# A change to a kernel

A Trainium2 kernel in raw Bass. Each change is traced through the code before it is run; then its result is given, and at the end why.

## The inputs

From the reference program:

~~~python
D_MODEL = 2048
BATCH = 1
SEQ = 256
DEPTH = 1
HEAD_DIM = 64
N_Q_HEADS = 16
N_KV_HEADS = 4
ATTN_WIDTH = N_Q_HEADS * HEAD_DIM
KV_WIDTH = N_KV_HEADS * HEAD_DIM
WINDOW = 128
BLOCK = 128
RWKV_HEAD = 64
N_RWKV_HEADS = 16
RWKV_WIDTH = N_RWKV_HEADS * RWKV_HEAD
DECAY_LORA = 64
AAA_LORA = 64
MV_LORA = 32
GATE_LORA = 160
RWKV_GN_EPS = 64e-5
ATTN_COLS = ATTN_WIDTH + 2 * KV_WIDTH
SHIFT_WIDTH = 3 * RWKV_WIDTH + DECAY_LORA + AAA_LORA + GATE_LORA
IN_WIDTH = ATTN_COLS + SHIFT_WIDTH + 2 * D_MODEL
N_GROUPS = 4
EXPERTS_PER_GROUP = 8
N_EXPERTS = N_GROUPS * EXPERTS_PER_GROUP
TOP_K = 2
EXPERT_HIDDEN = D_MODEL // 4
MOE_BLOCK = 128
NORM_EPS = 1e-5
kernel_name = "hybrid_swa_rwkv7_hmoe"
~~~

The reference program's inputs, by name, type and shape:

~~~text
x: float32 [1, 256, 2048]
attn_norm_w: float32 [1, 2048]
w_in: float32 [1, 2048, 8992]
shift_mix: float32 [1, 3360]
attn_sinks: float32 [1, 16]
rwkv_w0: float32 [1, 1024]
rwkv_w_up: float32 [1, 64, 1024]
rwkv_a0: float32 [1, 1024]
rwkv_a_up: float32 [1, 64, 1024]
rwkv_g_up: float32 [1, 160, 1024]
rwkv_k_k: float32 [1, 1024]
rwkv_k_a: float32 [1, 1024]
rwkv_r_k: float32 [1, 16, 64]
rwkv_ln_w: float32 [1, 1024]
rwkv_ln_b: float32 [1, 1024]
vres_down: float32 [0, 2048, 32]
vres_mix: float32 [0, 32]
vres_up: float32 [0, 32, 1024]
vres_v0: float32 [0, 1024]
w_branch_a: float32 [1, 1024, 2048]
w_branch_b: float32 [1, 1024, 2048]
w_out: float32 [1, 2048, 2048]
ffn_norm_w: float32 [1, 2048]
router_group_w: float32 [1, 2048, 4]
router_group_b: float32 [1, 4]
router_expert_w: float32 [1, 2048, 32]
router_expert_b: float32 [1, 32]
expert_w_gate: float32 [1, 32, 2048, 512]
expert_w_up: float32 [1, 32, 2048, 512]
expert_w_down: float32 [1, 32, 512, 2048]
final_norm_w: float32 [2048]
~~~

## The kernel

This version passes the check below. Parts that the changes do not touch are left out, as marked.

~~~python
import concourse.bass as bass
from concourse import mybir
from contextlib import ExitStack
F32 = mybir.dt.float32
F32R = mybir.dt.float32r
I32 = mybir.dt.int32
ALU = mybir.AluOpType
ACT = mybir.ActivationFunctionType
AX = mybir.AxisListType
P = 128
TOK = 256
TT = TOK // P
D = 2048
KT = D // P
# ... lines 15 to 18 left out
HALVES = 2
# ... lines 20 to 30 left out
LORA_W = 2 * LORA + GLORA
GA0 = LORA0 + LORA_W
# ... lines 33 to 37 left out
SLOT = 4096
RING = 4
# ... lines 40 to 43 left out
_at = 0
for _name, _n in VEC_ROWS:
# ... lines 46 to 51 left out
_at = 0
for _name, _n in CONST_COLS:
# ... lines 54 to 56 left out
def constants():
# ... lines 58 to 73 left out
    lv = [(t < x) & (t // (2 * b) == x // (2 * b)) & (t // b != x // b) for b in (1, 2, 4, 8, 16, 32)]
# ... lines 75 to 101 left out
def hybrid_layer(nc, a, out):
    with ExitStack() as ctx:
# ... lines 104 to 106 left out
        def S(name):
            if name not in sems:
                sems[name] = ctx.enter_context(nc.semaphore(name))
            return sems[name]
        ring = sb("ring", [P, RING, SLOT])
# ... lines 112 to 130 left out
        ps = ctx.enter_context(nc.psum_tensor("ps", [P, 8, 512], F32))
        def over(stack, name, shape, dt=F32R):
            return stack.enter_context(nc.sbuf_tensor(name, shape, dt))
        with ExitStack() as early:
            over(early, "below_w", [P, 15104], F32)
            w3 = [over(early, f"w_{x}", [P, 3, 1024]) for x in ("hi", "lo")]
            w1 = [over(early, f"w4_{x}", [P, 1, 1024]) for x in ("hi", "lo")]
# ... lines 138 to 143 stand in the diff
            n_hi, n_lo = (over(late, f"n_{x}", [P, KT, TOK]) for x in ("hi", "lo"))
            over(late, "below_v", [P, 25344 - 20480], F32)
            v3 = [over(late, f"v_{x}", [P, 3, 1024]) for x in ("hi", "lo")]
        arena = sb("arena", [P, 17152 + 15360])
        def C(name, n=None, at=0):
            w = dict(CONST_COLS)[name]
# ... lines 150 to 154 left out
        def A(at, n):
            return arena[:, at:at + n]
# ... lines 157 to 160 left out
        HT, ZB, LZ0, LW0, AT0, T0 = 0, 4096, 10240, 11008, 15104, 17152
        hT = A(HT, 4096).rearrange("p (k t) -> p k t", k=KT)
        zT = A(ZB, 6144).rearrange("p (c t) -> p c t", c=24)
        lz = A(LZ0, 768).rearrange("p (c t) -> p c t", c=3)
        wua, g1w, g2w, w0row = (A(LW0 + 1024 * i, 1024) for i in range(4))
# ... lines 166 to 173 stand in the diff
        probsT = U(2, 2).rearrange("p (b h q) -> p b h q", b=2, h=8)
        qT = U(4, 2).rearrange("p (c t) -> p c t", c=8)
        kTa = A(T0 + 6144, 512).rearrange("p (c t) -> p c t", c=2)
        vA = A(T0 + 6656, 512).rearrange("p (a c) -> p a c", a=TT)
        gates = [[A(8192 + 1024 * (2 * b + g), 1024).rearrange("p (a n) -> p a n", a=TT) for g in range(2)] for b in range(2)]
# ... lines 179 to 185 stand in the diff
        YS = A(27392, 512)
        GC, UC = A(27904, 512), A(28416, 512)
        OH = A(28928, 256)
        OHW = A(29184, 256)
        CTB = A(29440, 256)
        SGT = A(29696, 128)
        HIDT = A(29824, 128)
# ... lines 193 to 200 left out
        def cols(c0, half, w):
            return w_in[:, c0:c0 + w].rearrange("(k p) n -> p k n", p=P)[:, 8 * half:8 * half + 8, :]
        def slot(n, w=512):
            return ring[:, n % RING, 0:8 * w].rearrange("p (k n) -> p k n", k=8)
        def pieces(b):
            return [(w1[x][:, 0, :] if b == 3 else w3[x][:, b, :]) for x in range(2)]
        def hf(x, k, t0=0, n=TOK):
            return (h_hi, h_lo)[x][:, k, t0:t0 + n]
# ... lines 209 to 212 left out
        PRODUCTS = ((0, 0), (0, 1), (1, 0))
        UZ, UQ, UL, UM, UO = 48, 24, 6, 32, 32
        GD = 3
        UG = 8 * GD
        UX = UQ + UL + UG
# ... lines 218 to 239 left out
        def v_piece(x):
            c = x // 4
            s = c % RING if x < UM else c % 2
            return s, ring[:, s, 1024 * (x % 4):1024 * (x % 4) + 1024]
        def q_buffer(x):
            return x % 3, 4 + UZ + x - 2 if x >= 3 else 4 + UZ - 4 + x + 1
        NZ = 0
# ... lines 247 to 258 stand in the diff
                return A(12288 if p else 0, EW)
            return ring[:, 2:4, :].rearrange("p s n -> p (s n)") if p == 1 else ring[:, 0:2, :].rearrange("p s n -> p (s n)")
        def second_up(i):
            return FW if i == 0 else place(4)[:, 2048 * (i - 1):2048 * i]
        assert NM % RING == 0 and NO % RING == 0
# ... lines 264 to 274 left out
        def _(sp):
            def load(n, dst, src, turn=0, per=0):
                if per or n >= RING:
                    sp.wait_ge(S("chunk_used"), turn * per + (n - RING + 1))
                sp.dma_start(dst, src).then_inc(S(f"slot_full{n % RING}"), 16)
            xv = a["x"][0].rearrange("(a p) d -> p a d", p=P)
            sp.dma_start(cst[:, 0:256], a["consts"][:, 0:256]).then_inc(S("ident_in"), 16)
            for t in range(TT):
                sp.dma_start(x_raw[:, t, :], xv[:, t, :]).then_inc(S(f"x_in{t}"), 16)
            zc = w_in.rearrange("(k p) n -> p k n", p=P)
            for c in range(4):
                load(NZ + c, slot(NZ + c), cols(Z0 + 512 * (c // 2), c % 2, 512))
            with sp.Fori(1, 3) as i:
                for c in range(4):
                    b, h = divmod(c, 2)
                    load(NZ + c, slot(NZ + c), zc[:, 8 * h:8 * h + 8, bass.ds(i * RW + (Z0 + 512 * b), 512)], turn=i, per=4)
            for c in range(6):
# ... lines 292 to 303 stand in the diff
                        sp.dma_start(rw[:, :, o:o + n], a[key][0].rearrange("(k p) n -> p k n", p=P)).then_inc(S("rw_in"), 16)
            wo = a["w_out"][0].rearrange("(k p) n -> p k n", p=P)
            eg = a["expert_w_gate"][0].rearrange("e (p k) h -> p e (k h)", p=P)
            eu = a["expert_w_up"][0].rearrange("e (p k) h -> p e (k h)", p=P)
            ed = a["expert_w_down"][0].rearrange("e (p k) n -> p e (k n)", p=P)
            for c in range(8):
                sp.wait_ge(S("chunk_used"), NM + 5 + c if c < 2 else NO + c - 1)
                sp.dma_start(ring[:, c % 2, :].rearrange("p (k n) -> p k n", k=8),
                             wo[:, 8 * (c % 2):8 * (c % 2) + 8, 512 * (c // 2):512 * (c // 2) + 512])\
                    .then_inc(S(f"slot_full{c % 2}"), 16)
                if 2 <= c < 6:
                    if c == 2:
                        sp.wait_ge(S("v_used"), UM)
                    if c == 4:
                        sp.wait_ge(S("chunk_used"), NO)
                    w = eg if c < 4 else eu
                    sp.dma_start(place(c // 2 - 1)[:, SLOT * (c % 2):SLOT * (c % 2) + SLOT], w[:, 0, SLOT * (c % 2):SLOT * (c % 2) + SLOT])\
                        .then_inc(S(f"place{c // 2 - 1}"), 16)
            def uload(i, expert, last_group=False):
                w = (eg, eu, ed)[i % 3][:, bass.ds(expert, 1), :].rearrange("p e n -> p (e n)")
                if last_group and i >= UPG - 3:
                    for ev, o, n in zip((("place1", "slot_full2"), ("slot_full0", "slot_full1", "up_last"),
                                         ("place3", "down_third", "down_last"))[i - UPG + 3],
                                        (0, SLOT, SLOT + 2048), (SLOT, 2048 if i >= UPG - 2 else SLOT, 2048)):
                        sp.dma_start(place(i)[:, o:o + n], w[:, o:o + n]).then_inc(S(ev), 16)
                else:
                    sp.dma_start(place(i), w).then_inc(S(f"place{i % 4}"), 16)
            for h in range(2):
                sp.wait_ge(S("chunk_used"), NE - 1 + h)
                sp.dma_start(place(2)[:, SLOT * h:SLOT * h + SLOT], ed[:, 0, SLOT * h:SLOT * h + SLOT]).then_inc(S("place2"), 16)
            sp.wait_ge(S("v_used"), UM + UO)
            uload(3, 1)
            sp.wait_ge(S("lg_ps"), 1)
            sp.dma_start(second_up(0), eu[:, 1, 0:2048]).then_inc(S("place0"), 16)
            for r in range(1, 4):
                sp.wait_ge(S("g0_rows"), r)
                sp.dma_start(second_up(r), eu[:, 1, 2048 * r:2048 * r + 2048]).then_inc(S("place0"), 16)
            for i in range(5, UPG):
                sp.wait_ge(S("unit_used"), i - 3)
                uload(i, i // 3)
            with sp.Fori(1, GROUPS - 1) as g:
                experts = [sp.snap(g * GE + j) for j in range(GE)]
                for i in range(UPG):
                    sp.wait_ge(S("unit_used"), g * UPG + (i - 3))
                    uload(i, experts[i // 3])
            for i in range(UPG):
                sp.wait_ge(S("unit_used"), (GROUPS - 1) * UPG + (i - 3))
                uload(i, NEXP - GE + i // 3, True)
            def store_out(turn):
                for n in range(2 * TT):
                    t, h = divmod(n, 2)
                    sp.wait_ge(S("fin"), 2 * TT * turn + n + 1)
# ... lines 356 to 358 left out
            over = sp.value_load(flag[0:1, 0:1], min_val=0, max_val=1)
            store_out(0)
            sp.wait_ge(S("stored"), 32 * TT)
            with sp.If(over > 0):
                sp.wait_ge(S("unit_used"), UPG * GROUPS)
                with sp.Fori(0, NEXP) as e:
                    sp.wait_ge(S("fb_dn_ps"), e * 2 + 1)
                    for s in range(4):
                        w = (eg if s < 2 else eu)[:, bass.ds(e, 1), SLOT * (s % 2):SLOT * (s % 2) + SLOT]
                        sp.dma_start(ring[:, s, :], w.rearrange("p e n -> p (e n)")).then_inc(S("fb_up_in"), 16)
                    sp.wait_ge(S("fb_up_used"), e + 1)
# ... lines 370 to 374 left out
                sp.wait_ge(S("stored"), 64 * TT)
        @block.gpsimd
        def _(pool):
# ... lines 378 to 380 left out
            for dst, src in ((sink[:, :], a["attn_sinks"][0].partition_broadcast(P)), (wua[0:64, :], a["rwkv_w_up"][0]),
                             (wua[64:128, :], a["rwkv_a_up"][0]), (g1w[:, :], a["rwkv_g_up"][0, 0:128, :]),
                             (g2w[0:32, :], a["rwkv_g_up"][0, 128:160, :]), (w0row[0:1, :], a["rwkv_w0"]),
                             (rbias[:, 0:4], a["router_group_b"][0].partition_broadcast(P)),
# ... lines 385 to 391 stand in the diff
                        pool.wait_ge(S("v1_ps"), 10 * hh + 2 * (lv - 1))
# ... lines 393 to 398 stand in the diff
            for nb in range(4):
                if nb == 2:
                    pool.dma_start(x_sb[:, :, :], a["x"][0].rearrange("(a p) d -> p a d", p=P)).then_inc(S("x2_in"), 16)
# ... lines 402 to 409 left out
        def _(pe):
            mm = nc.tensor.matmul
            def full(n, turn=0, per=0):
                pe.wait_ge(S(f"slot_full{n % RING}"), turn * (16 * per // RING) + 16 * (n // RING + 1))
# ... lines 414 to 442 left out
            def unit(buf, out, ks, start, stop):
                hi, lo = pieces(buf)
# ... lines 445 to 460 left out
            for x in range(UQ):
# ... lines 462 to 479 left out
                last.then_inc(S("w_used"), 1)
            pe.wait_ge(S("qk_done"), 8)
            for y in range(UL):
                h, t = divmod(y, 3)
                m = (128, 128, 32)[t]
                pe.wait_ge(S("w_lo"), UZ + UQ + y + 1)
                hi, lo = pieces(q_buffer(UQ + y)[0])
# ... lines 487 to 490 left out
                last.then_inc(S("w_used"), 1)
            for y in range(UG):
# ... lines 493 to 495 left out
                pe.wait_ge(S("w_lo"), UZ + UQ + UL + y + 1)
                hi, lo = pieces(q_buffer(UQ + UL + y)[0])
                for t in range(TT):
                    for i in range(2):
                        for p, (w, v) in enumerate(PRODUCTS):
# ... lines 501 to 523 stand in the diff
            pe.wait_ge(S("qk_done"), 10)
            pe.wait_ge(S("va_done"), 2)
            pe.wait_ge(S("gate_out"), 4)
            for u in range(4):
                n, hg = divmod(u, 2)
                if u:
                    pe.wait_ge(S("pv_done"), u)
                for j in range(4):
                    for hp in range(2):
                        r = slice(64 * hp, 64 * hp + 64)
# ... lines 534 to 540 stand in the diff
                for kb in range(n + 1):
# ... lines 542 to 548 stand in the diff
                    kv = 2 * hg + hp
                    o = ps[64 * (j % 2):64 * (j % 2) + 64, 0, 128 * (2 * hp + j // 2):128 * (2 * hp + j // 2) + 128]
# ... lines 551 to 557 stand in the diff
            pairs = [(cp, hp, ci, j) for ci in range(2) for j in range(4) for hp in range(2) for cp in range(2)]
# ... lines 559 to 564 left out
            for hh in range(HALVES):
# ... lines 566 to 575 left out
                for j in range(HJ):
                    t = j // 2
                    if j % 2 == 0:
                        wl = mm(ps[:, t, :], lz[0:64, 0, 128 * t:128 * t + 128], wua[0:64, hc:hc + 512], start=True, stop=False)
                    else:
                        wl = mm(ps[:, t, :], C("ones")[0:1, :], w0row[0:1, hc:hc + 512], start=False, stop=True)
                    al = mm(ps[:, 2 + j // 2, 256 * (j % 2):256 * (j % 2) + 256],
# ... lines 583 to 589 stand in the diff
                        for cp in range(2):
# ... lines 591 to 597 left out
                pe.wait_ge(S("a_done"), hh + 1)
# ... lines 599 to 617 stand in the diff
                for cp, hp, ci, j in pairs:
# ... lines 619 to 624 left out
                for cp, hp, ci, j in pairs:
                    r, q, c = slice(64 * hp, 64 * hp + 64), slice(64 * cp, 64 * cp + 64), 2 * ci + cp
# ... lines 627 to 633 stand in the diff
                    r, q, c = slice(64 * hp, 64 * hp + 64), slice(64 * cp, 64 * cp + 64), 2 * ci + cp
# ... lines 635 to 637 left out
                for cp, hp, ci, j in pairs:
                    r = slice(64 * hp, 64 * hp + 64)
# ... lines 640 to 646 stand in the diff
                        last = tp(ps[:, ci, 128 * j:128 * j + 128], BT[:, j, 128 * ci:128 * ci + 128])
# ... lines 648 to 659 left out
                for lv in range(1, 6):
                    pe.wait_ge(S("ltm_done"), 5 * hh + lv)
                    pe.wait_ge(S("x_done"), 10 * hh + 2 * lv)
                    for cp, hp, ci, j in pairs:
                        q = slice(64 * cp, 64 * cp + 64)
                        last = mm(ps[across(cp, hp), hp, 256 * ci + 64 * j:256 * ci + 64 * j + 64], blk(U(6), hp, ci, j)[q],
# ... lines 666 to 672 stand in the diff
                    pe.wait_ge(S("v1_done"), 10 * hh + 2 * lv)
                    pe.wait_ge(S("xt_done"), 12 * hh + 2 * lv)
                    if lv < 5:
# ... lines 676 to 681 left out
                    for hp in range(2):
                        for cp, ci, j in quads:
                            w = across(cp, hp)
# ... lines 685 to 700 stand in the diff
                def nA(hp, ci, j):
# ... lines 702 to 706 left out
                for cp, hp, ci, j in pairs:
# ... lines 708 to 720 stand in the diff
                    y = ps[across(cp, hp), hp, o]
# ... lines 722 to 729 left out
                for c in (1, 2):
                    ci, cp = divmod(c, 2)
                    if c > 1:
                        pe.wait_ge(S("s_done"), 2 * hh + c - 1)
                    for j in range(HJ):
                        for hp in range(2):
                            r = slice(64 * hp, 64 * hp + 64)
                            o = 512 * cp + 256 * ci + 64 * j
# ... lines 738 to 744 stand in the diff
                    for j in range(HJ):
                        for hp in range(2):
                            r = slice(64 * hp, 64 * hp + 64)
# ... lines 748 to 754 stand in the diff
                    mm(o, g1w[:, hc + 128 * j:hc + 128 * j + 128], lz[:, 1, :], start=True, stop=False)
# ... lines 756 to 758 left out
                for j in range(HJ):
                    for ci in range(2):
# ... lines 761 to 769 stand in the diff
                        for p, (w, x) in enumerate(PRODUCTS):
# ... lines 771 to 857 left out
            def experts(g, first, last_group):
# ... lines 859 to 876 left out
                for j in range(GE):
# ... lines 878 to 888 left out
                    if new:
                        gate_rows(0, 3).then_inc(S("g0_rows"), 1)
                        pe.wait_ge(S("g0_rows"), 4)
                        pe.sem_inc(S("unit_used"), 1)
                    else:
                        landed(3 * j)
                        pe.wait_ge(S("gc_done"), g * 4 + j)
# ... lines 896 to 902 stand in the diff
                        first_scatter()
                    def up_wave(i):
                        if last_expert and i != 1:
                            ev, count = (("slot_full0", SLOT_LOADS), None, ("slot_full1", SLOT_LOADS), ("up_last", 0))[i]
                            pe.wait_ge(S(ev), count + 16)
# ... lines 908 to 971 left out
            over = pe.value_load(flag[0:1, 0:1], min_val=0, max_val=1)
# ... lines 973 to 1005 left out
        def _(act):
# ... lines 1007 to 1076 left out
            def lora_out(t):
                m = (128, 128, 32)[t]
                act.wait_ge(S("z_done"), 4 + 24)
                act.wait_ge(S("w_used"), 4 + UZ + UQ + 3 + t + 1)
                f(zs[0:m, t, :], ps[0:m, 4 + t, TOK:2 * TOK], ACT.Copy).then_inc(S("z_rest"), 1)
                act.wait_ge(S("zs_done"), 5 + 24 + t + 1)
                f(lz[0:m, t, :], zs[0:m, t, :], ACT.Copy, scale=omm[0:m, t:t + 1]).then_inc(S("za_done"), 1)
            gate_tile = [0]
            def gate_out():
                q = gate_tile[0]
                gate_tile[0] += 1
                b, t = divmod(q, 2)
# ... lines 1089 to 1095 stand in the diff
                    .then_inc(S("gate_out"), 1)
                act.wait_ge(S("gate_out"), q + 1)
                act.dma_start(gate_d[:, t, 512 * b:512 * b + 512], gtmp[:, t, :]).then_inc(S(f"gate_stored{t}"), 16)
            for x in range(UX + LAG):
                if x < UX:
                    n, src, shape = q_piece(x)
                    if x % 4 == 0 and x < UQ or x in (UQ, UQ + 3) or x >= UQ + UL and (x - UQ - UL) % 4 == 0:
                        act.wait_ge(S(f"slot_full{n % RING}"), 16 * (n // RING + 1))
                    buf, used = q_buffer(x)
                    act.wait_ge(S("w_used"), used)
                    f(shape(pieces(buf)[0]), src, ACT.Copy).then_inc(S("w_hi"), 1)
# ... lines 1107 to 1111 left out
                elif e == UQ - 1:
                    act.wait_ge(S("w_used"), 4 + UZ + UQ)
                    for t in range(TT):
                        f(vA[:, t, :], ps[:, 2 + t, 0:KV_W], ACT.Copy, scale=rstd[:, 4 + t:5 + t]).then_inc(S("va_done"), 1)
                elif UQ + 3 <= e < UQ + UL:
                    lora_out(e - UQ - 3)
                elif e >= UQ + UL and (e - UQ - UL) % 8 == 7:
# ... lines 1119 to 1121 left out
                    gate_out()
# ... lines 1123 to 1126 left out
            def v_hi(y):
# ... lines 1128 to 1154 stand in the diff
                act.wait_ge(S("half_ps"), half_at("a", hh))
                for j in range(HJ):
                    last = f(U(5)[:, 256 * j:256 * j + 256], ps[:, 2 + j // 2, 256 * (j % 2):256 * (j % 2) + 256],
                             ACT.Sigmoid, bias=vec("a0", HJ * hh + j))
# ... lines 1159 to 1166 stand in the diff
                    for dst, w, sgn in ((8, 0, 1.0), (9, 0, -1.0), (10, 1, 1.0)):
# ... lines 1168 to 1173 stand in the diff
                def blocks(ap, w):
# ... lines 1175 to 1186 stand in the diff
                f(U(4, 2).rearrange("p (g x) -> p g x", g=16)[:, :, 0:64],
                  ps[:, 2:4, :].rearrange("p b (g x) -> p (b g) x", g=8), ACT.Copy).then_inc(S("mv_done"), 1)
                for lv in range(1, 6):
                    for hp in range(2):
                        act.wait_ge(S("v1_ps"), 10 * hh + 2 * (lv - 1) + hp + 1)
                        if lv > 1:
                            act.wait_ge(S("wt_ps"), 10 * hh + 2 * (lv - 2) + hp + 1)
# ... lines 1194 to 1214 stand in the diff
                    f(m_hi[:, 0:4, :], yT[:, 0:4, :], ACT.Copy).then_inc(S("m_hi_done"), 1)
                    v_hi(1)
                    v_hi(2)
            act.wait_ge(S("y_done"), HALVES)
            assert gate_tile[0] == 16
            f(m_hi[:, 4:8, :], yT[:, 4:8, :], ACT.Copy).then_inc(S("m_hi_done"), 1)
            def n_hi_out(nb):
                for t in range(TT):
                    o, i = n_block(nb, t)
                    act.wait_ge(S("mtr_ps"), TT * nb + t + 1)
                    f(n_hi[o], i, ACT.Copy).then_inc(S("n_hi_done"), 1)
# ... lines 1226 to 1258 left out
            over = act.value_load(flag[0:1, 0:1], min_val=0, max_val=1)
# ... lines 1260 to 1307 left out
        def _(dve):
# ... lines 1309 to 1332 left out
            dve.sem_inc(S("w_used"), 4)
# ... lines 1334 to 1379 left out
            def z_lo(x, i):
                n, src = z_piece(x)
                hi, lo = (o.rearrange("p (k n) -> p k n", k=8) for o in pieces(x % 4))
                dve.wait_ge(S("w_hi"), i * 16 + (x + 1))
                v.tensor_tensor(lo, src, hi.bitcast(F32), ALU.subtract).then_inc(S("w_lo"), 1)
                if x % 4 == 3:
                    dve.wait_ge(S("w_lo"), i * 16 + (x + 1))
                    dve.sem_inc(S("chunk_used"), 1)
# ... lines 1388 to 1430 left out
            for x in range(UX + LAG):
                if x < UX:
                    n, src, shape = q_piece(x)
                    hi, lo = (shape(o) for o in pieces(q_buffer(x)[0]))
                    dve.wait_ge(S("w_hi"), UZ + x + 1)
                    v.tensor_tensor(lo, src, hi.bitcast(F32), ALU.subtract).then_inc(S("w_lo"), 1)
                    if x % 4 == 3 and x < UQ or x in (UQ + 2, UQ + 5) or x >= UQ + UL and (x - UQ - UL) % 4 == 3:
                        dve.wait_ge(S("w_lo"), UZ + x + 1)
                        dve.sem_inc(S("chunk_used"), 1)
# ... lines 1440 to 1451 left out
            for u in range(4):
                n, hg = divmod(u, 2)
                w = 128 * (n + 1)
                sc = ps[:, 0:4, :].rearrange("p b (j k) -> p (b j) k", j=2)
# ... lines 1456 to 1474 left out
            def v_lo(y):
                hi, lo = late_pieces(y % 3)
# ... lines 1477 to 1480 left out
                    dve.sem_inc(S("chunk_used"), 1)
# ... lines 1482 to 1484 left out
            for hh in range(HALVES):
# ... lines 1486 to 1533 left out
                mt = ps[:, 0:4, :].rearrange("p b (g w x) -> p (b g) w x", g=4, w=2)
# ... lines 1535 to 1588 left out
                v.tensor_tensor(g16(U(5)), g16(Y), rep(gn[:, 0, :], 64), ALU.subtract).then_inc(S("yc_done"), 1)
# ... lines 1590 to 1752 left out
            over = dve.value_load(flag[0:1, 0:1], min_val=0, max_val=1)
# ... lines 1754 to 1848 left out
def kernel(**inputs):
# ... lines 1850 to 1858 left out
    for key, arr in arrays.items():
        aps[key[3:]] = nc.dram_tensor(key, arr.shape, _mybir.dt.from_np(arr.dtype), kind="ExternalInput").ap()
# ... lines 1861 to 1864 left out
~~~

## The check

Each version is built for the chip and then run in the instruction-level simulator with its race detector on. The run must end, and the outputs must be finite and agree with the reference within bounds. A version can fail by a data race, a semaphore race, a deadlock, NaN or inf, wrong values, a read of memory that it has not written, or a refusal by the build. The simulator fills memory that was never written with NaN and refuses most reads of bytes that still belong to an earlier tile.

## Change 1, to the kernel above

~~~diff
--- before.py
+++ after.py
@@ -138,6 +138,8 @@
             over(early, "below_h", [P, 1024], F32)
             h2 = over(early, "h_both", [P, KT, 2, TOK])
             h_hi, h_lo = (h2[:, :, x, :] for x in range(2))
+        with ExitStack() as mid:
+            f4 = [over(mid, f"f_{x}", [P, 4, 512]) for x in ("hi", "lo")]
         with ExitStack() as late:
             m_hi, m_lo = (over(late, f"m_{x}", [P, KT, TOK]) for x in ("hi", "lo"))
             over(late, "below_n", [P, 4096], F32)
@@ -166,8 +168,10 @@
         attnT = A(AT0, 2048).rearrange("p (c t) -> p c t", c=8)
         yT = zT[:, 16:24, :]
         def U(i, n=1):
+            if i >= 7:
+                return ring[:, 2:4, :].rearrange("p s n -> p (s n)")[:, 1024 * (i - 7):1024 * (i - 7 + n)]
             return A(T0 + 1024 * i, 1024 * n)
-        x_sb = U(4, 4).rearrange("p (a d) -> p a d", a=TT)
+        x_sb = A(T0 + 4096, 4096).rearrange("p (a d) -> p a d", a=TT)
         x_raw = A(ZB, 4096).rearrange("p (a d) -> p a d", a=TT)
         junk = U(0, 4).rearrange("p (a d) -> p a d", a=TT)
         probs = U(0, 2).rearrange("p (h k) -> p h k", h=8)
@@ -179,7 +183,7 @@
         hfn = A(8192, 4096).rearrange("p (a d) -> p a d", a=TT)
         fout = A(0, 4096).rearrange("p (a d) -> p a d", a=TT)
         hfT = A(8192, 4096).rearrange("p (k t) -> p k t", k=KT)
-        rw = U(14)[:, 0:576].rearrange("p (k n) -> p k n", k=KT)
+        rw = A(T0 + 14336, 576).rearrange("p (k n) -> p k n", k=KT)
         junk3 = A(20480, 512)
         sspart = rs[:, 1100:1108]
         XS = A(25344, 2048).rearrange("p (k s) -> p k s", k=KT)
@@ -247,12 +251,45 @@
         NQ = NZ + 12
         NL = NQ + 6
         NG = NL + 2
+        NF = NG + 2 * GD
         NM = NG + 16
         NO = NM + 8
         NE = NO + 8
+        UF = (8 - GD) * KT
+        F0 = UZ + UX
         UPG = 3 * GE
         EW = 2 * SLOT
-        SLOT_LOADS = 16 * (NO // RING + 4)
+        def slot_of(n):
+            return n % RING if n < NF else (n - NF) % 2 if n < NM else (n - NM) % RING
+        def landed_by(n):
+            return 16 * sum(slot_of(i) == slot_of(n) for i in range(n + 1))
+        SLOT_LOADS = landed_by(NM + 4) + 64
+        SLOT2_LOADS = landed_by(NM + 6)
+        FILL_U = ((13, 2, 1), (13, 2, 1), (22, 3, 1), (22, 3, 1))
+        FILL_H = (dict(wl=1, ks=1, vtr=3, bon=12, l=3, mt=1, v1=(1, 1, 1, 1, 1), ua=2, s=1, yy=6, end=7),
+                  dict(wl=1, ks=1, vtr=3, bon=10, l=3, mt=1, v1=(1, 1, 1, 1, 1), ua=2, s=1, yy=5, end=0))
+        FILLS, _n = {}, 0
+        for _u, _row in enumerate(FILL_U):
+            for _at, _c in zip(("sc", "pt", "pv"), _row):
+                FILLS[_u, _at] = (_n, _n + _c)
+                _n += _c
+        for _hh, _row in enumerate(FILL_H):
+            for _at in ("wl", "ks", "vtr", "bon", "l", "mt"):
+                FILLS[f"h{_hh}", _at] = (_n, _n + _row[_at])
+                _n += _row[_at]
+            for _lv in range(1, 6):
+                FILLS[f"h{_hh}", f"v{_lv}"] = (_n, _n + _row["v1"][_lv - 1])
+                _n += _row["v1"][_lv - 1]
+            for _at, _c in (("ua", _row["ua"]), ("s1", _row["s"]), ("s2", _row["s"]), ("yy", _row["yy"]), ("end", _row["end"])):
+                FILLS[f"h{_hh}", _at] = (_n, _n + _c)
+                _n += _c
+        assert _n == 2 * UF, _n
+        def f_src(y):
+            return ring[:, slot_of(NF + y // 8), 512 * (y % 8):512 * (y % 8) + 512]
+        def f_pieces(y):
+            return [f4[x][:, y % 4, :] for x in range(2)]
+        def pieces_after(key):
+            return min(UF, FILLS[key][1] // 2 + 4)
         def place(n):
             p = n % 4
             if p % 2 == (p > 1):
@@ -292,12 +329,21 @@
                 load(NQ + c, slot(NQ + c), cols(512 * (c // 2), c % 2, 512))
             for h in range(2):
                 load(NL + h, slot(NL + h, LORA_W), cols(LORA0, h, LORA_W))
-            for c in range(16):
+            for c in range(2 * GD):
                 load(NG + c, slot(NG + c), cols(GA0 + 512 * (c // 2), c % 2, 512))
+            for c in range(2 * GD, 16):
+                n = NG + c
+                sp.wait_ge(S("chunk_used"), NF - 1 + (c - 2 * GD) if c < 2 * GD + 2 else n - 1)
+                sp.dma_start(ring[:, slot_of(n), :].rearrange("p (k n) -> p k n", k=8), cols(GA0 + 512 * (c // 2), c % 2, 512))\
+                    .then_inc(S(f"slot_full{slot_of(n)}"), 16)
             wa = a["w_branch_a"][0].rearrange("(k p) n -> p k n", p=P)
             wb = a["w_branch_b"][0].rearrange("(k p) n -> p k n", p=P)
             for c in range(8):
-                load(NM + c, slot(NM + c), (wa, wb)[c % 2][:, :, 512 * (c // 2):512 * (c // 2) + 512])
+                if c == 2:
+                    sp.wait_ge(S("yc_done"), HALVES)
+                sp.wait_ge(S("chunk_used"), NM - 1 + c if c < 2 else NM if c < 4 else NM + c - 3)
+                sp.dma_start(ring[:, c % RING, :].rearrange("p (k n) -> p k n", k=8),
+                             (wa, wb)[c % 2][:, :, 512 * (c // 2):512 * (c // 2) + 512]).then_inc(S(f"slot_full{c % RING}"), 16)
                 if c == 4:
                     sp.wait_ge(S("y_done"), HALVES)
                     for o, n, key in ((0, 4, "router_group_w"), (4, 32, "router_expert_w")):
@@ -385,7 +431,18 @@
                              (rbias[:, 4:36], a["router_expert_b"][0].partition_broadcast(P))):
                 pool.dma_start(dst, src).then_inc(S("small_in"), 16)
             pool.wait_ge(S("const_in"), 16)
+            f_at = [0]
+            def f_lo(upto):
+                for y in range(f_at[0], max(upto, f_at[0])):
+                    hi, lo = f_pieces(y)
+                    pool.wait_ge(S("w_hi"), F0 + y + 1)
+                    pool.tensor_tensor(lo, f_src(y), hi.bitcast(F32), ALU.subtract).then_inc(S("w_lo"), 1)
+                    if y % 8 == 7:
+                        pool.wait_ge(S("w_lo"), F0 + y + 1)
+                        pool.sem_inc(S("chunk_used"), 1)
+                f_at[0] = max(upto, f_at[0])
             for hh in range(HALVES):
+                f_lo(pieces_after((f"h{hh}", "bon")))
                 pool.wait_ge(S("lt_done"), hh + 1)
                 for lv in range(1, 6):
                     if lv > 1:
@@ -393,6 +450,8 @@
                     pool.tensor_tensor(U(6).rearrange("p (g x) -> p g x", g=16),
                                        U(8).rearrange("p (g x) -> p g x", g=16),
                                        tile16(C("lvlT", 64, 64 * lv)), ALU.mult).then_inc(S("ltm_done"), 1)
+                    f_lo(pieces_after((f"h{hh}", "mt" if lv == 1 else f"v{lv - 1}")))
+            f_lo(UF)
             pool.wait_ge(S("m_lo_done"), 3)
             for t in range(TT):
                 pool.wait_ge(S(f"gate_stored{t}"), 16 * 8)
@@ -501,23 +560,21 @@
                             last = mm(ps[:, GD_BANK[b] + t, :], hf(v, 2 * n + i, 128 * t, 128), (hi, lo)[w][:, 512 * i:512 * i + 512],
                                       start=n == 0 and i == 0 and p == 0, stop=n == 7 and i == 1 and p == 2)
                 last.then_inc(S("w_used"), 1)
-            gate_part = [2 * GD * KT]
-            def gate_mm(count):
-                for m in range(gate_part[0], gate_part[0] + count):
-                    tile, k = divmod(m, KT)
-                    b, t = divmod(tile, TT)
-                    n = NG + 2 * b + k // 8
-                    if k == 0 and tile >= 2 * GD + 2:
-                        pe.wait_ge(S("gate_out"), tile - 1)
-                    if k % 8 == 0:
-                        full(n)
-                    last = mm(ps[:, 6 + tile % 2, :], hT[:, k, 128 * t:128 * t + 128], slot(n)[:, k % 8, :],
-                              start=k == 0, stop=k == KT - 1)
-                    if t and k % 8 == 7:
-                        last.then_inc(S("chunk_used"), 1)
+            def gate_mm(key):
+                for m in range(*FILLS[key]):
+                    y, t = divmod(m, TT)
+                    b, k = divmod(y, KT)
+                    if t == 0:
+                        pe.wait_ge(S("w_lo"), F0 + y + 1)
+                    if k == 0 and b:
+                        pe.wait_ge(S("gate_out"), 2 * (GD + b - 1) + t + 1)
+                    for p, (w, v) in enumerate(PRODUCTS):
+                        last = mm(ps[:, 6 + t, :], hf(v, k, 128 * t, 128), f_pieces(y)[w],
+                                  start=k == 0 and p == 0, stop=k == KT - 1 and p == 2)
+                    if t:
+                        last.then_inc(S("w_used"), 1)
                     elif k == KT - 1:
                         last.then_inc(S("gate_ps"), 1)
-                gate_part[0] += count
             sc = ps[:, 0:4, :].rearrange("p b (j k) -> p (b j) k", j=2)
             pt = [ps[:, 4:6, :].rearrange("p b (h q) -> p (b h) q", h=4),
                   ps[:, 2:4, :].rearrange("p b (h q) -> p (b h) q", h=4)]
@@ -534,7 +591,7 @@
                         last = mm(sc[:, 4 * hp + j, 0:128 * (n + 1)], qT[r, 4 * hg + j, 128 * n:128 * n + 128],
                                   kTa[r, hg, 0:128 * (n + 1)], start=True, stop=True)
                 last.then_inc(S("sc_ps"), 1)
-                gate_mm((10, 10, 17, 17)[u])
+                gate_mm((u, "sc"))
                 if u == 0:
                     pe.wait_ge(S("gate_out"), 2 * GD)
                 pe.wait_ge(S("pr_done"), u + 1)
@@ -542,7 +599,7 @@
                     for h in range(8):
                         last = tp(pt[kb][:, h, :], probs[:, h, 128 * kb:128 * kb + 128])
                 last.then_inc(S("pt_ps"), 1)
-                gate_mm((2, 2, 3, 3)[u])
+                gate_mm((u, "pt"))
                 pe.wait_ge(S("pt_done"), (1, 2, 4, 6)[u])
                 for h in range(8):
                     hp, j = divmod(h, 4)
@@ -551,7 +608,7 @@
                     for kb in range(n + 1):
                         last = mm(o, vA[:, kb, 64 * kv:64 * kv + 64], probsT[:, kb, h, :], start=kb == 0, stop=kb == n)
                 last.then_inc(S("pv_ps"), 1)
-                gate_mm(1)
+                gate_mm((u, "pv"))
             def blk(ap, hp, ci, j, w=64):
                 o = w * (8 * hp + 4 * ci + j)
                 return ap[:, o:o + w]
@@ -583,7 +640,7 @@
                             wua[64:128, hc + 128 * j:hc + 128 * j + 128], lz[64:128, 0, :], start=True, stop=True)
                 wl.then_inc(S("half_ps"), 1)
                 al.then_inc(S("half_ps"), 1)
-                gate_mm(1)
+                gate_mm((f"h{hh}", "wl"))
                 pe.wait_ge(S("sg_done"), hh + 1)
                 for j in range(HJ):
                     for t in range(TT):
@@ -599,19 +656,19 @@
                 for b in range(2):
                     last = mm(ps[:, 2 + b, :], C("blk"), U(7)[:, 512 * b:512 * b + 512], start=True, stop=True)
                 last.then_inc(S("half_ps"), 1)
-                gate_mm(1)
+                gate_mm((f"h{hh}", "ks"))
                 pe.wait_ge(S("nrm_done"), hh + 1)
                 for ci in range(2):
                     for j in range(HJ):
                         last = tp(ps[:, 2 + ci, 128 * j:128 * j + 128], yT[:, HJ * hh + j, 128 * ci:128 * ci + 128])
                 last.then_inc(S("half_ps"), 1)
-                gate_mm(3)
+                gate_mm((f"h{hh}", "vtr"))
                 pe.wait_ge(S("rk_done"), hh + 1)
                 pe.wait_ge(S("P_done"), hh + 1)
                 for b in range(2):
                     last = mm(ps[:, 4 + b, :], C("blk"), U(12)[:, 512 * b:512 * b + 512], start=True, stop=True)
                 last.then_inc(S("half_ps"), 1)
-                gate_mm(11)
+                gate_mm((f"h{hh}", "bon"))
                 def tk(ap, c):
                     return ap[:, 64 * c:64 * c + 64]
                 pe.wait_ge(S("arbk"), hh + 1)
@@ -627,7 +684,7 @@
                     last = mm(ps[q, 2 + 2 * hp + ci, 128 * j:128 * j + 128], tk(BT[r, j, :], c),
                               AR[r, j, :, 64 * c:64 * c + 64], start=True, stop=True)
                 last.then_inc(S("half_ps"), 1)
-                gate_mm(3)
+                gate_mm((f"h{hh}", "l"))
                 pe.wait_ge(S("x0_done"), hh + 1)
                 pe.wait_ge(S("lt_done"), hh + 1)
                 for cp, hp, ci, j in pairs:
@@ -640,7 +697,7 @@
                     last = mm(ps[across(cp, hp), 4 + hp, 256 * ci + 64 * j:256 * ci + 64 * j + 64],
                               tk(AR[r, j, 0, :], 2 * ci + cp), C("ident")[r, 64 * hp:64 * hp + 64], start=True, stop=True)
                 last.then_inc(S("half_ps"), 1)
-                gate_mm(2)
+                gate_mm((f"h{hh}", "mt"))
                 pe.wait_ge(S("mt_done"), hh + 1)
                 for ci in range(2):
                     for j in range(HJ):
@@ -666,7 +723,7 @@
                                   blk(U(12), hp, ci, j)[q], start=True, stop=True)
                         if (cp, ci, j) == (1, 1, HJ - 1):
                             last.then_inc(S("v1_ps"), 1)
-                    gate_mm(2 if lv == 1 else 1)
+                    gate_mm((f"h{hh}", f"v{lv}"))
                     if lv == 1:
                         pe.wait_ge(S("mv_done"), hh + 1)
                         pe.wait_ge(S("kt_done"), hh + 1)
@@ -685,16 +742,13 @@
                             last = mm(ps[w, 4 + hp, 256 * ci + 64 * j:256 * ci + 64 * j + 64], blk(U(14), hp, ci, j)[w],
                                       blk(U(13), hp, ci, j)[w], start=True, stop=True)
                         last.then_inc(S("wt_ps"), 1)
-                    if 1 < lv < 4:
-                        gate_mm(1)
-                gate_mm(1)
                 pe.wait_ge(S("xt_done"), 12 * hh + 12)
                 for cp, hp, ci, j in pairs:
                     q, w = slice(64 * cp, 64 * cp + 64), across(cp, hp)
                     last = mm(ps[q, 2 + 2 * hp + ci, 128 * j:128 * j + 128], blk(U(13), hp, ci, j)[w],
                               blk(MVA, hp, ci, j, 128)[w], start=True, stop=True)
                 last.then_inc(S("half_ps"), 1)
-                gate_mm(2)
+                gate_mm((f"h{hh}", "ua"))
                 pe.wait_ge(S("ua_done"), hh + 1)
                 def nU(hp, ci, j):
                     return blk(UA, hp, ci, j, 128)[:, 0:64]
@@ -708,13 +762,11 @@
                     q, r, o = slice(64 * cp, 64 * cp + 64), slice(64 * hp, 64 * hp + 64), slice(256 * ci + 64 * j, 256 * ci + 64 * j + 64)
                     last = mm(ps[r, 2 + cp, o], nA(hp, ci, j)[q], blk(U(2), hp, ci, j)[q], start=True, stop=True)
                 last.then_inc(S("half_ps"), 1)
-                gate_mm(1)
                 for cp, hp, ci, j in pairs:
                     q, r, o = slice(64 * cp, 64 * cp + 64), slice(64 * hp, 64 * hp + 64), slice(256 * ci + 64 * j, 256 * ci + 64 * j + 64)
                     mm(ps[r, 4 + cp, o], blk(U(3), hp, ci, j)[q], blk(U(7), hp, ci, j)[q], start=True, stop=False)
                     last = mm(ps[r, 4 + cp, o], blk(U(2), hp, ci, j)[q], nU(hp, ci, j)[q], start=False, stop=True)
                 last.then_inc(S("half_ps"), 1)
-                gate_mm(1)
                 pe.wait_ge(S("rb_done"), hh + 1)
                 for cp, hp, ci, j in pairs:
                     q, o = slice(64 * cp, 64 * cp + 64), slice(256 * ci + 64 * j, 256 * ci + 64 * j + 64)
@@ -738,7 +790,7 @@
                             last = mm(ps[r, 4, 256 * (c - 1) + 64 * j:256 * (c - 1) + 64 * j + 64], U(10)[r, o:o + 64], state(c, hp, j),
                                       start=True, stop=True)
                     last.then_inc(S("s_ps"), 1)
-                    gate_mm(1)
+                    gate_mm((f"h{hh}", f"s{c}"))
                 pe.wait_ge(S("s_done"), 2 * hh + 2)
                 for c in (1, 2, 3):
                     ci, cp = divmod(c, 2)
@@ -748,7 +800,7 @@
                             last = mm(ps[across(cp, hp), 2 + hp, 256 * ci + 64 * j:256 * ci + 64 * j + 64],
                                       tk(AR[r, j, 1, :], c), state(c, hp, j), start=True, stop=True)
                 last.then_inc(S("half_ps"), 1)
-                gate_mm(6)
+                gate_mm((f"h{hh}", "yy"))
                 pe.wait_ge(S("y0_done"), hh + 1)
                 for j in range(HJ):
                     o = ps[:, 4 + j // 2, 256 * (j % 2):256 * (j % 2) + 256]
@@ -761,9 +813,7 @@
                         last = tp(ps[:, j // 2, 256 * (j % 2) + 128 * ci:256 * (j % 2) + 128 * ci + 128],
                                   U(4)[:, 512 * ci + 128 * j:512 * ci + 128 * j + 128])
                 last.then_inc(S("half_ps"), 1)
-                if hh == 0:
-                    gate_mm(8)
-            assert gate_part[0] == 16 * KT
+                gate_mm((f"h{hh}", "end"))
             def late_unit(left, buf, bank, ks, start, stop):
                 for t in range(TT):
                     for n, k in enumerate(ks):
@@ -896,7 +946,7 @@
                         for i in range(4):
                             if last_expert and i == 2:
                                 first_scatter()
-                                pe.wait_ge(S("slot_full2"), SLOT_LOADS - 48)
+                                pe.wait_ge(S("slot_full2"), SLOT2_LOADS + 16)
                             last = gate_rows(j, i)
                         last.then_inc(S("unit_used"), 1)
                     if not (new or last_expert):
@@ -1089,7 +1139,7 @@
                 if b < GD:
                     act.wait_ge(S("w_used"), 4 + UZ + UQ + UL + 8 * b + 8)
                 else:
-                    act.wait_ge(*((S("chunk_used"), NG + 2 * b + 2) if t else (S("gate_ps"), b + 1 - GD)))
+                    act.wait_ge(*((S("w_used"), 4 + F0 + KT * (b - GD + 1)) if t else (S("gate_ps"), b - GD + 1)))
                 if q >= 2:
                     act.wait_ge(S(f"gate_stored{t}"), 16 * b)
                 f(gtmp[:, t, :], ps[:, GD_BANK[b] + t if b < GD else 6 + t, :], ACT.Sigmoid, scale=rstd[:, 4 + t:5 + t])\
@@ -1128,27 +1178,45 @@
                 s, src = v_piece(y)
                 if y % 4 == 0:
                     c = y // 4
-                    act.wait_ge(S(f"slot_full{s}"), 16 * (NM // RING + (c // RING + 1 if y < UM else 3 + (c - 8) // 2)))
+                    act.wait_ge(S(f"slot_full{s}"), landed_by(NM + c) if y < UM else landed_by(NM + 4 + s) + 16 * ((c - 8) // 2 + 1))
                 if y >= 3:
                     act.wait_ge(S("v_used"), y - 2)
                 f(late_pieces(y % 3)[0], src, ACT.Copy).then_inc(S("v_hi"), 1)
+            f_at = [0]
+            def f_hi(upto):
+                for y in range(f_at[0], max(upto, f_at[0])):
+                    if y % 8 == 0:
+                        act.wait_ge(S(f"slot_full{slot_of(NF + y // 8)}"), landed_by(NF + y // 8))
+                    if y >= 4:
+                        act.wait_ge(S("w_used"), 4 + F0 + y - 3)
+                    f(f_pieces(y)[0], f_src(y), ACT.Copy).then_inc(S("w_hi"), 1)
+                f_at[0] = max(upto, f_at[0])
+            act.wait_ge(S("h_lo_done"), 8)
+            f_hi(4)
             for u in range(4):
                 n, hg = divmod(u, 2)
                 w = 128 * (n + 1)
-                if u:
+                if u == 2:
                     gate_out()
+                    gate_out()
+                if u == 3:
+                    f_hi(2 * KT + 4)
+                    gate_out()
+                    gate_out()
+                f_hi(pieces_after((u, "sc")) - (3, 3, 5, 5)[u])
                 act.wait_ge(S("sm_done"), u + 1)
                 f(probs[:, :, 0:w], probs[:, :, 0:w], ACT.Exp).then_inc(S("ex_done"), 1)
                 f(aes[:, :], aes[:, :], ACT.Exp).then_inc(S("ex_done"), 1)
-                if u == 3:
-                    gate_out()
+                f_hi(pieces_after((u, "sc")))
                 act.wait_ge(S("pt_ps"), u + 1)
                 for kb in range(n + 1):
                     f(probsT[:, kb, :, :], ps[:, 4 - 2 * kb:6 - 2 * kb, :].rearrange("p b (h q) -> p (b h) q", h=4),
                       ACT.Copy).then_inc(S("pt_done"), 1)
+                f_hi(pieces_after((u, "pt")))
                 act.wait_ge(S("pv_ps"), u + 1)
                 f(attnT[:, 4 * hg:4 * hg + 4, 128 * n:128 * n + 128], ps[:, 0, :].rearrange("p (c q) -> p c q", c=4),
                   ACT.Copy).then_inc(S("pv_done"), 1)
+                f_hi(pieces_after((u, "pv")))
             for hh in range(HALVES):
                 act.wait_ge(S("half_ps"), half_at("wl", hh))
                 f(U(4).rearrange("p (b n) -> p b n", b=2), ps[:, 0:2, :], ACT.Sigmoid).then_inc(S("sg_done"), 1)
@@ -1159,8 +1227,13 @@
                 last.then_inc(S("a_done"), 1)
                 act.wait_ge(S("kkr_done"), hh + 1)
                 f(U(7), U(6), ACT.Square).then_inc(S("sq_done"), 1)
+                f_hi(pieces_after((f"h{hh}", "wl")))
+                if hh == 1:
+                    gate_out()
+                    gate_out()
                 act.wait_ge(S("half_ps"), half_at("ks", hh))
                 f(U(11).rearrange("p (b n) -> p b n", b=2), ps[:, 2:4, :], ACT.Sqrt).then_inc(S("nrm_done"), 1)
+                f_hi(pieces_after((f"h{hh}", "ks")))
                 act.wait_ge(S("half_ps"), half_at("cum", hh))
                 for cp in range(2):
                     cum = ps[:, 4 - 4 * cp:6 - 4 * cp, :].rearrange("p b (g w n) -> p (b g) w n", g=4, w=2)
@@ -1168,6 +1241,7 @@
                         last = f(U(dst).rearrange("p (g c n) -> p g c n", g=8, c=2)[:, :, cp, :], cum[:, :, w, :], ACT.Exp,
                                  scale=sgn * DECAY_C)
                 last.then_inc(S("P_done"), 1)
+                f_hi(pieces_after((f"h{hh}", "vtr")))
                 def byhead(dst, banks, ev):
                     f(dst, ps[:, banks:banks + 2, :].rearrange("p b (j h x) -> p (b j) h x", j=4, h=2), ACT.Copy)\
                         .then_inc(S(ev), 1)
@@ -1175,12 +1249,18 @@
                     return ap.rearrange("p (h g x) -> p g h x", h=2, g=8, x=w)
                 act.wait_ge(S("half_ps"), half_at("vtr", hh))
                 byhead(blocks(U(7), 64), 2, "vt2_done")
-                gate_out()
+                if hh == 0:
+                    f_hi(3 * KT + 4)
+                    gate_out()
+                    gate_out()
+                f_hi(pieces_after((f"h{hh}", "bon")))
+                f_hi(pieces_after((f"h{hh}", "l")))
                 act.wait_ge(S("half_ps"), half_at("at", hh))
                 f(U(4, 2).rearrange("p (g x) -> p g x", g=16)[:, :, 64:128],
                   ps[:, 4:6, :].rearrange("p b (g x) -> p (b g) x", g=8), ACT.Copy).then_inc(S("at_done"), 1)
                 act.wait_ge(S("half_ps"), half_at("bt", hh))
                 byhead(blocks(U(2), 64), 0, "bt_done")
+                f_hi(pieces_after((f"h{hh}", "mt")))
                 act.wait_ge(S("half_ps"), half_at("kt", hh))
                 byhead(blocks(U(3), 64), 4, "kt_done")
                 act.wait_ge(S("half_ps"), half_at("mv", hh))
@@ -1194,21 +1274,22 @@
                         else:
                             act.wait_ge(S("xt_done"), 12 * hh + 2)
                         f(U(14)[:, 512 * hp:512 * hp + 512], ps[:, hp, :], ACT.Copy).then_inc(S("v1_done"), 1)
-                    if lv == 4 - hh:
-                        gate_out()
+                    f_hi(pieces_after((f"h{hh}", f"v{lv}")))
                 act.wait_ge(S("half_ps"), half_at("ua", hh))
                 f(U(12, 2).rearrange("p (b n) -> p b n", b=4), ps[:, 2:6, :], ACT.Copy, scale=-1.0)\
                     .then_inc(S("ua_done"), 1)
+                f_hi(pieces_after((f"h{hh}", "ua")))
                 act.wait_ge(S("half_ps"), half_at("y0", hh))
                 f(U(8).rearrange("p (b n) -> p b n", b=2), ps[:, 0:2, :], ACT.Copy).then_inc(S("y0_done"), 1)
+                f_hi(pieces_after((f"h{hh}", "s2")) + 1)
                 act.wait_ge(S("yc_done"), hh + 1)
                 f(U(4), U(5), ACT.Square).then_inc(S("ysq_done"), 1)
                 act.wait_ge(S("var_done"), hh + 1)
                 f(gn[:, 1, :], gn[:, 1, :], ACT.Sqrt).then_inc(S("gsd_done"), 1)
-                if hh == 0:
+                f_hi(pieces_after((f"h{hh}", "end")))
+                if hh == 1:
+                    act.wait_ge(S("w_used"), 4 + F0 + UF)
                     gate_out()
-                else:
-                    act.wait_ge(S("chunk_used"), NG + 16)
                     f(m_hi[:, 8:16, :], attnT, ACT.Copy).then_inc(S("m_hi_done"), 1)
                     v_hi(0)
                     gate_out()
~~~

### Trace

1. Hunks in order.
- @138: adds `f4`, two [P, 4, 512] tensors in a closed stack.
- @166/@179: `U(i)` for i >= 7 moves to ring slots 2 and 3. `x_sb` and `rw` are written with arena addresses.
- @247: adds NF, `slot_of`, `landed_by`, `FILLS`, `f_src`, `f_pieces`, `pieces_after`. SLOT_LOADS is rebuilt and SLOT2_LOADS is new.
- @292: SP loads gate chunks 26..35 into slots 0/1, and gives NM chunks new waits.
- @385/@393: Pool gains `f_lo` (w_hi, w_lo, chunk_used).
- @501 to @761: PE fills use split pieces in banks 6/7 (w_lo, w_used, gate_ps, gate_out).
- @896: slot_full2 count.
- @1089 to @1194: ACT waits, `f_hi`, `gate_out` placement, `v_hi` counts.

2. Addresses. The arena is 32512 floats. Early stack: `below_w` 0..15104, w3 to 21248, w1 to 23296, `below_h` to 24320, h2 to 32512, so it ends with the arena. h2 therefore lies at T0+7168 onward, exactly the old U(7)..U(14). f4 hi is 0..2048 and lo 2048..4096, the bytes of `hT`. `act.wait_ge(S("h_lo_done"), 8)` stands before the first `f_hi`; the lines that raise h_lo_done are left out. No space grows. U(7..14) is 8192 floats, exactly slots 2 and 3, and `U(12, 2)` stays inside.

3. Does anything overwrite h2 before the fills end? kTa and vA end at T0+7168. The v pieces (25344..31488) are first written by `v_hi(0)`, now behind `act.wait_ge(S("w_used"), 4 + F0 + UF)`, the last fill. `rw` waits for y_done 2. PE issues the half 1 transposes after all fills and MATMULs complete in program order (the Trainium skill, the TensorE page), so that wait covers it too. x_sb waits on m_lo_done. m_hi[8:16] shares f lo and also follows the w_used wait.

4. Chunks: NZ 0, NQ 12, NL 18, NG 20, NF 26, NM 36, NO 44. Chunk 26 goes to slot 0, last held by 24, and waits 25. Chunk 27 goes to slot 1, held by 25, and waits 26. Chunk 28 waits 27; chunk 35 waits 34. NM+0 waits 35, NM+1 waits 36, NM+4 waits 37, NM+7 waits 40. Each is the count after the former occupant. Pool adds 80/8 = 10 increments to DVE's 26, giving 36.

5. Can Pool's first chunk_used increment stand in for DVE's 26th? Pool increments at y = 7. For u = 0 ACT issues `f_hi(10 - 3)`, y 0..6, then waits `sm_done` 1, and only then issues y = 7. DVE raises sm_done in its u loop, after the q loop holding the 26th `sem_inc`. Ordered. Pool's w_lo follows f_hi, which follows ACT's last loop gate_out on w_used, itself after DVE's w_lo 102.

6. slot_full counts. Slot 0: seven loads below 26, so chunk 26 needs 128. Five gate loads, then NM is 13 loads, NM+4 is 14; four w_out loads give `landed_by(NM + 4) + 64`. Slot 1 matches. Slot 2: six, then NM+2 and NM+6, total eight; the last group's load is `SLOT2_LOADS + 16`. The old value, 240 - 48 = 192, was likewise eleven loads plus one. `v_hi` for c = 8, 9 gives one load past NM+4+s.

7. FILLS ends: u0 13,15,16; u1 29,31,32; u2 54,57,58; u3 80,83,84; h0 wl 85, ks 86, vtr 89, bon 101, l 104, mt 105, v5 110, ua 112, s1 113, s2 114, yy 120, end 127; h1 128,129,132,142,145,146,151,153,154,155,160,160. The assert holds at 160.

8. gate_out. Bank reuse at m = 32, 64, 96, 128 needs gate_out 7, 9, 11, 13. ACT drains q 6,7 at u = 2 (m = 31 is in u1 pv), q 8,9 at u = 3 after `f_hi(36)`, which needs piece 31 used, m = 63, in the u3 sc fill. q 10,11 follow `f_hi(52)` in h0, needing piece 47, m = 95, before PE stops at 96. q 12,13 follow h1 `f_hi(68)`, needing m = 127, in the wl fill. Calls: 6 + 8 + 2 = 16.

9. Can PE, ACT and Pool block each other? Piece y needs w_used 4 + F0 + y - 3, so y-4 consumed. u0: 13 products need seven pieces; `f_hi(7)` gives them. u2: the fill needs 27 pieces and `f_hi(26)` gives 26, then ACT waits sm_done 3. sc_ps was incremented before that fill, so DVE answers and `f_hi(31)` follows. h0: Pool makes 54 lows before `lt_done`; PE needs 53 through mt and v1. At lv 1 Pool wants 56, and ACT issued 56 with key l, needing m = 103, inside l. `f_hi(s2)+1` = 62 in h0 needs m = 115, in yy. No cycle.

10. Same call in h1: 155//2 + 4 = 81, capped to 80, plus 1 = 81. `f_hi(81)` therefore issues y = 80, past UF. Is it harmful? It waits slot_full0 for `landed_by(36)`; SP loads chunk 36 once chunk_used is 35, reached at Pool y = 71, so it passes. It also needs piece 76 consumed, m = 153, inside s1.

11. Following y = 80: it writes f4 hi slot 0, whose piece 76 PE and Pool have finished. It reads landed data in slot 0. No later fill reads the copy. The extra w_hi increment comes after every Pool target on the same ACT queue. Later m_hi[0:4] is written by ACT itself, behind its `var_done` wait; DVE raises `var_done` only after waiting for ACT's `ysq_done`, which follows the stray copy. Slot 0's next load waits chunk_used 37, after later ACT v_hi work. A stray copy, without effect.

12. PE fill: each (y, t) issues three products into bank 6 + t, start at k = 0 and p = 0 only, stop at k = 15. The banks are separate, so one start does not clear the other's bits. Bank 7 now starts at m = 1; PE already waits gate_out 4, and the wait for 6 before pt fits the third pair being in banks 4/5. The value of GD_BANK is left out.

13. Lifetime of U(7..14) in slots 2 and 3. Chunks 22 and 23 are consumed before half 0. NM+2 and NM+3 wait `yc_done` 2, when DVE has read Y. Later printed reads include U(4), U(5), g1w and lz. In the old code v_hi(0) already overwrote U(8) shortly after. DVE's later lines and the definitions of AR and BT are left out; no printed line reads a moved block after yc_done.

14. Pool operands are all SBUF, legal for it. Its low-slot reuse is ordered through w_hi, which ACT raises only after w_used; its chunk_used increment follows its own w_lo wait.

15. Weighing: the stray y = 80 is harmless, and counts, slots and waits agree. The riskiest access is NM+2/NM+3 over the moved scratch, closed in print by `sp.wait_ge(S("yc_done"), HALVES)`. The remaining doubt is the hidden DVE lines. A pass is forecast.

Verdict before the run: it passes the check (chance of passing: 79 in 100).

### Result

The version failed with a semaphore race.

~~~text
SemaphoreRace: DVE (I-9203) increments semaphore 107:chunk_used from 36 to 37 and is not ordered after SP (I-151)'s wait for it >= 36, which can be met by Pool (I-604) (incremented it to 36) and also by this update: on hardware the wait may pass after either.
~~~

## Trying a fix

The message says SP's wait for `chunk_used` >= 36 may be met by Pool's increment to 36 or by DVE's from 36 to 37. DVE supplies 26 counts in the z and q loops, Pool ten in `f_lo`. Change 1 gave Pool the last ten. At y = 79 Pool raises `w_lo` first and `chunk_used` only after its own wait. PE needs only that `w_lo`; its `w_used` releases ACT's `v_hi(0)`, and DVE's `v_lo` then reaches its `sem_inc`. Nothing on that path follows Pool's `sem_inc` or SP's wait, so a count of 36 could lack Pool's share. Trace step 5 orders only the handover from DVE to Pool. The one back to DVE needs an edge; a DVE wait for NM = 36 before the first `v_lo` covers SP's waits for c = 1, 2 and 3.

~~~diff
--- before.py
+++ after.py
@@ -1555,4 +1555,6 @@
             dve.wait_ge(S("pv_ps"), 4)
             def v_lo(y):
+                if y == 0:
+                    dve.wait_ge(S("chunk_used"), NM)
                 hi, lo = late_pieces(y % 3)
                 dve.wait_ge(S("v_hi"), y + 1)
~~~

DVE's increment to 37 now follows all 36 counted increments, so no wait for 36 can be met without Pool's last one. No count or space changes. Pool's tenth increment needs only `w_lo` at F0 + 80, which already precedes `v_hi(0)`, so the new wait should close no cycle. The remaining risk is a hidden fault: DVE lines left out may still read the scratch moved to slots 2 and 3 after `yc_done`. A pass is more likely. Chance of passing: 77 in 100.

The patched version passed the check.

The run confirms the reported race gone; nothing was run on a chip. The new wait cures it by ordering DVE's update after Pool's last, though DVE may no longer run ahead of that increment. That `v_lo` follows `v_hi` is printed in the patch, as `dve.wait_ge(S("v_hi"), y + 1)`; that its first call has y = 0 rests on left-out lines, which the try did not say. The stray y = 80 remains; capping `f_hi(pieces_after((f"h{hh}", "s2")) + 1)` at UF would remove it, untested.

## Why change 1 failed

An increment that a wait did not count, but that could meet it in place of a counted one, is safe only when it is ordered after that wait or after the increments counted. The first kernel had the second order: `act.wait_ge(S("chunk_used"), NG + 16)` before `v_hi(0)`.

On a chip the code suggests no harm: either increment follows `w_lo` = F0 + 80, so chunk 35 has been read. Not run.

The trace in hindsight. Step 5 asked whether Pool's first increment could stand in for DVE's 26th, but not the reverse handover. Step 4 listed one of the three waits for 36, that of NM+1, left out those of NM+2 and NM+3, and added "Each is the count after the former occupant", which does not ask whose increment supplies the count. Step 14 noted that Pool's "chunk_used increment follows its own w_lo wait" without asking who waits for that increment.

Printed code pointed to the gap. The last ACT hunk removes `act.wait_ge(S("chunk_used"), NG + 16)` and puts a `w_used` wait in its place. Step 3 cited the new wait for memory lifetime and did not weigh the removed one as a semaphore order.

Step 15's "counts, slots and waits agree" was therefore false for the waits on 36. Its riskiest access was also misplaced: it named the scratch in slots 2 and 3, and the patched version passed with that left as it was. The recounted numbers of steps 2, 6, 7 and 10 hold, and the stray y = 80 is not the reported fault.

To carry over. When a change moves a counter's increments to another engine, check each handover in both directions: where a wait is for a count reached before the next engine's first increment, and that increment could meet it in place of a counted one, that increment must follow the increments that the wait counts, or the wait itself, not only the work they report. Treat a removed wait on that counter as an order that may be lost.
